# A change to a kernel

A Trainium2 kernel in raw Bass. Each change is traced through the code before it is run; then its result is given, and at the end why.

## The inputs

From the reference program:

~~~python
D_MODEL = 1024
BATCH = 1
SEQ = 256
DEPTH = 2
F32 = jnp.float32
EPS = 1e-6
MEM_LEN = 256
MAX_POS_OFFSET = 1024
SSM_WIDTH = 512
SSM_GROUP = 16
SSM_GROUPS = SSM_WIDTH // SSM_GROUP
SSM_STATE = 64
DT_MIN = 1e-3
DT_MAX = 1e-1
ATT_HEAD_DIM = 64
ATT_SLOTS = 4
DIL_PAIRS = ((128, 1), (512, 4), (2048, 16))
N_DIL = len(DIL_PAIRS)
ATT_HEADS = ATT_SLOTS * N_DIL
ATT_WIDTH = ATT_HEADS * ATT_HEAD_DIM
ATT_OUT = ATT_SLOTS * ATT_HEAD_DIM
BLOCK = 128
ROPE_THETA = 10000.0
X_HEADS = 4
X_HEAD_DIM = 128
X_WIDTH = X_HEADS * X_HEAD_DIM
N_BRANCH = 3
IN_COLS = SSM_WIDTH + 3 * ATT_WIDTH + X_WIDTH + N_BRANCH * D_MODEL
D_FF = 2816
N_EXPERTS = 8
TOP_K = 2
D_FF_EXPERT = 3584
N_DENSE = (DEPTH + 1) // 2
N_MOE = DEPTH // 2
kernel_name = 'hybrid_s5_dilated_memory_moe_block'
~~~

The reference program's inputs, by name, type and shape:

~~~text
x: float32 [1, 256, 1024]
mem: float32 [1, 256, 1024]
positions: int32 [1, 256]
norm_mix: float32 [2, 1024]
w_in: float32 [2, 1024, 6400]
ssm_a_re: float32 [2, 32, 64]
ssm_a_im: float32 [2, 32, 64]
ssm_log_dt: float32 [2, 32]
ssm_b_re: float32 [2, 32, 64, 16]
ssm_b_im: float32 [2, 32, 64, 16]
ssm_c_re: float32 [2, 32, 16, 64]
ssm_c_im: float32 [2, 32, 16, 64]
ssm_d: float32 [2, 512]
ssm_w_glu: float32 [2, 512, 1024]
w_ssm_out: float32 [2, 512, 1024]
att_q_norm: float32 [2, 64]
att_k_norm: float32 [2, 64]
w_att_out: float32 [2, 256, 1024]
norm_mem: float32 [2, 1024]
w_mem_kv: float32 [2, 1024, 1024]
mem_q_norm: float32 [2, 128]
mem_k_norm: float32 [2, 128]
w_mem_out: float32 [2, 512, 1024]
w_o: float32 [2, 1024, 1024]
norm_ffn: float32 [2, 1024]
ffn_w_gate: float32 [1, 1024, 2816]
ffn_w_up: float32 [1, 1024, 2816]
ffn_w_down: float32 [1, 2816, 1024]
moe_w_router: float32 [1, 1024, 8]
moe_w_gate: float32 [1, 8, 1024, 3584]
moe_w_up: float32 [1, 8, 1024, 3584]
moe_w_down: float32 [1, 8, 3584, 1024]
~~~

## The kernel

This version passes the check below. Parts that the changes do not touch are left out, as marked.

~~~python
import math
from contextlib import ExitStack
import numpy as np
import concourse.bass as bass
from concourse import mybir
F32 = mybir.dt.float32
F32R = mybir.dt.float32r
I32 = mybir.dt.int32
ALU = mybir.AluOpType
ACT = mybir.ActivationFunctionType
AX = mybir.AxisListType
P = 128
BANK = 512
# ... lines 14 to 21 left out
def decoder_trunk(nc, x_in, mem_in, positions, norm_mix, w_in, a_re, a_im, log_dt, b_re, b_im,
# ... lines 23 to 25 left out
    _, SEQ, D = x_in.shape
# ... lines 27 to 29 left out
    KD = D // P
# ... lines 31 to 51 left out
    FE = moe_gate.shape[3]
    assert SEQ == MEM == 2 * P and 2 * STATE == P and L == 2 and HD == 64 and XD == P
    TILE = 2048
    KT = TILE // BANK
    R = 3
# ... lines 57 to 64 left out
    CAP, GROUP = 3 * 32, 32
# ... lines 66 to 68 left out
    HALVES, BLOCK = 2 * NE, FE // 8
    WIDE = 4 * BLOCK
    RH, RD = KD + 3, 7
    DOWN_TILES = FE // 2 // (2 * P)
    HIDDEN = 2 * KD * HALVES - RD
    PLACE = [m % RH for m in range(HIDDEN)]
    ARRIVALS = [PLACE[:m + 1].count(PLACE[m]) for m in range(HIDDEN)]
    PRIOR = [max((i for i in range(m) if PLACE[i] == PLACE[m]), default=None) for m in range(HIDDEN)]
    def ring_index(n):
        return n if n < KD else n - RD
    def ring_tile(m):
        return m if m < KD else m + RD
    LANDED_USED = ring_tile(max(m for m in range(HIDDEN) if PLACE[m] < 3)) + 1
    assert BLOCK <= BANK and 2 * DOWN_TILES * 2 * P == FE and WIDE == 2 * DOWN_TILES * P
# ... lines 83 to 86 left out
    def sem(name):
        if name not in sems:
            sems[name] = ctx.enter_context(nc.semaphore(name))
        return sems[name]
    def buffers(stack):
        return lambda name, shape, dt=F32: stack.enter_context(nc.sbuf_tensor(name, shape, dt))
    with ctx:
        sb = buffers(ctx)
        ps = ctx.enter_context(nc.psum_tensor("ps", [P, 8, BANK], F32))
        def renamed(name, shape, dt):
            with ExitStack() as place:
                return place.enter_context(nc.sbuf_tensor(name, shape, dt))
        sb("edge", [P, 224])
        x = sb("x", [P, C, D])
        end_halves = renamed("end_halves", [P, 2, BANK], F32R)
        end_hi, end_lo = end_halves[:, 0], end_halves[:, 1]
        h_hi = renamed("h_hi", [P, C, D], F32R)
        in_hi = renamed("in_hi", [P, KD, SEQ], F32R)
        h = sb("h", [P, C, D])
# ... lines 106 to 113 left out
        with ExitStack() as idle_ring:
            aT_last = buffers(idle_ring)("aT_last", [P, 2, BANK], F32R)
            h_lo = buffers(idle_ring)("h_lo", [P, C, D], F32R)
# ... lines 117 to 121 left out
        before = sb("before", [P, P])
# ... lines 123 to 139 left out
        aT_end = renamed("aT_end", [P, 2 * DOWN_TILES, CAP], F32)
        memT = sb("memT", [P, KD, MEM])
        aT = renamed("aT", [P, 2 * DOWN_TILES, CAP], F32)
# ... lines 143 to 213 left out
        ring_d = renamed("ring_d", [P, RD, TILE], F32)
# ... lines 215 to 234 left out
        with ExitStack() as at_work:
            acts = buffers(at_work)("acts", [P, 3, BLOCK])
            y_rows = buffers(at_work)("y_rows", [P, D])
# ... lines 238 to 241 left out
        y_hi = fb("y_hi", [P, D], F32R)
        y_lo = fb("y_lo", [P, D], F32R)
        disp_plain = renamed("disp_plain", [P, C, 2, P], F32)
        disp = fb("disp", [P, C, 2, P], F32R)
        dispT = fb("dispT", [P, C * P], F32R)
        lg = fb("lg", [P, C, NE])
        cmp_ = fb("cmp", [P, 2, C, NE, NE])
        tie = fb("tie", [P, NE, NE])
        sel = fb("sel", [P, C, NE], F32R)
        rank = fb("rank", [P, C, NE])
        gate = fb("gate", [P, C, NE])
        slot_of = fb("slot_of", [P, C, NE + 1])
        rstat = fb("rstat", [P, 8])
        most = fb("most", [P, 1], I32)
        counts = fb("counts", [P, NE])
        place = fb("place", [P, SORTED])
        rank_at = fb("rank_at", [P, SORTED])
        at_place = fb("at_place", [P, SORTED, SORTED])
        order = fb("order", [P, SORTED])
        order_i = fb("order_i", [P, SORTED], I32)
        slot_at = fb("slot_at", [P, C, NE])
        gate_at = fb("gate_at", [P, C, NE])
        spill = fb("spill", [P, NE])
        ffn.close()
        TURNS = MOE_TILES // RM
        def groups(e):
            return 2 if e in SHORT else 3
        def slots(e):
            return GROUP * groups(e)
        def first_row(e):
            return 1 + sum(slots(i) for i in range(e))
        slot_rows = nc.dram_tensor("slot_rows", [first_row(NE - 1), D], F32).ap()
        landed = ring_h[:].rearrange("p r n -> p (r n)")[:, 0:2 * C * D].rearrange("p (i c d) -> p i c d", c=C, d=D)
        def by_rows(t):
            return t.rearrange("(c p) d -> p c d", p=P)
        def gathers_before(pair):
            return pair
        def combines_before(e):
            return e - (NE - 1)
        def down_place(n):
            return (n + 2) % RD
        def hidden_place(n):
            if KD <= n < KD + RD:
                r = down_place(n - KD)
                return ring_d[:, r, 0:WIDE], (full_d[r], 16 * EARLIER[r])
            m = ring_index(n)
            return hidden_tile(PLACE[m]), (full_h[PLACE[m]], 16 * ARRIVALS[m])
        def hidden_tile(k):
            if k >= KD:
                return (spare_place[:], memory_place[:], rows_place[:])[k - KD]
            return ring_h[:, k, :] if k < KD - 1 else hT[:].rearrange("p k t -> p (k t)")[:, 0:WIDE]
        def down_rounds(e):
# ... lines 294 to 299 stand in the diff
                       ((1, 0, 0), (1, 1, 2), (1, 1, 0), (1, 1, 1)))
        def taken_blocks(part):
            return range(part * KT, (part + 1) * KT)
        def last_rows_of(half):
            return slice(2 * GROUP * half, 2 * GROUP * (half + 1))
        def own_columns(e):
            return e % 3 * P
        def pair_at(h):
            return (h // 4 + 1, h % 2) if h % 4 in (2, 3) and h < HALVES - 4 else None
        def activations(h):
            return aT if h < HALVES - 1 else aT_end
        def by_quarters(t):
            return t.rearrange("p (b i j) -> p i b j", i=4, j=2 * GROUP)
        def expert_tile(p):
            return ring_e[:, p % RM, :] if p % RM < RM - 1 else hT[:].rearrange("p k t -> p (k t)")
        def flat(t):
            names = "abcd"[:len(t.shape) - 1]
            return t[:].rearrange(f"p {' '.join(names)} -> p ({' '.join(names)})")
        def spread(a, axis, n):
            a = a.unsqueeze(axis)
            shape = list(a.shape)
            shape[axis] = n
            return a.to_broadcast(shape)
        def gmask(c, g):
            o = NG * P * c + g * (c + 1) * P
            return mask[:, o:o + (c + 1) * P]
        ADD_BANKS = (3, 6, 7, 2)
        LOGIT_BANKS = (0, 1)
        ADD_BY_ROWS = ((0, 0), (0, 1), (1, 0), (1, 1))
        ADD_BY_HALVES = ((0, 0), (1, 0), (0, 1), (1, 1))
        TABLE_PIECES = ((0, 4), (4, NJ))
        def visit_groups(v):
            return range(4 * v, 4 * v + 4)
        def table(t, j0, j1):
            return t[:, j0:j1, :].rearrange("p j t -> p (j t)")
        sout = z[:, :, 0:SSM]
        xT = (xT_hi, xT_lo)
        inputs_split = (in_hi, xT_lo)
        memory = (xT_hi, mem_lo)
        gTs = (gT_hi, gT_lo)
        soT = (soT_hi, soT_lo)
        oatt = z[:, :, Q0:Q0 + SLOTS * HD]
        oT = (xT_hi[:, 0:2], xT_lo[:, 0:2])
        omem = z[:, :, MQ0:MQ0 + XW]
        omT = (xT_hi[:, KT:KT + XH], xT_lo[:, KT:KT + XH])
        sig = z[:, :, K0:K0 + SSM]
        merged = h
        b_raws = (z[:, 1, GATE0:GATE0 + 2 * NJ * GCH].rearrange("p (r j c) -> p r j c", r=2, j=NJ), b_raw_next[:])
        b_bars = (z[:, 1, GATE0 + 512:GATE0 + 512 + 2 * NJ * 2 * GCH].rearrange(
# ... lines 349 to 360 left out
        def mix_tiles(l):
# ... lines 362 to 370 left out
            t += [blocks(w_att_out[l], 0, 2, 0, D)]
# ... lines 372 to 437 left out
        full_h = [sem(f"expert_tile_arrived_{r}") for r in range(RH)]
        FIRST_PASS = [PLACE.count(r) for r in range(RH)]
        full_d = [*full, *up_full, sem("last_place_arrived")]
        MIXED = BASE[1] + MIX_TILES
        PAIRS = [MIX_TILES + i for i in range(4)] + [MIX_TILES + 3 * f - 1 + i for f in range(2, NF) for i in range(2)]
        EARLIER = [len(range(r, MIXED, R)) for r in range(R)] + [sum(n % R == r for n in PAIRS) for r in range(R)] + [0]
        EARLIER = [count + 1 for count in EARLIER]
# ... lines 445 to 452 left out
        def load_matrices(queue, l):
            s = lparams
            for r, w in enumerate((b_re, b_im)):
                queue.dma_start(b_raws[l][:, r], w[l].rearrange("(j g) p c -> (g p) j c", g=2)).then_inc(s, 16)
            for r, w in enumerate((c_re, c_im)):
# ... lines 458 to 461 left out
        def _(sp):
            def load(n, src, shift=0, blocks_=None, cols_=slice(None)):
                if n >= R:
                    i = n - R if n < BASE[1] + R else n - R - BASE[1]
                    if MIX_TILES <= i and n < BASE[1] + R:
                        sp.wait_ge(sem("lo_ready"), i - MIX_TILES + 1 + R * shift)
                    else:
                        name, count = USES[i]
                        sp.wait_ge(sem(name), count + (0 if n < BASE[1] + R else {"columns_done": COL_TILES}.get(name, MIDDLE)))
                v = ring[:, n % R, :].rearrange("p (k n) -> p k n", k=blocks_ or src.shape[1])
                sp.dma_start(v[:, :, cols_], src).then_inc(full[n % R], 16)
                return v
            sp.dma_start(h[:], mem_in[0].rearrange("(c p) d -> p c d", p=P)).then_inc(sem("mem_loaded"), 16)
            for i, g in enumerate((norm_mix, norm_mem, norm_ffn)):
                sp.dma_start(par_rows[i * L * KD:(i + 1) * L * KD, :], g.rearrange("l (k p) -> (l k) p", p=P)).then_inc(
                    sem("par_loaded"), 16)
            o = 3 * L * KD
            for g, n in ((ssm_d, L * KS), (g_mq, L), (g_mk, L)):
                sp.dma_start(par_rows[o:o + n, :], g.rearrange("l (k p) -> (l k) p", p=P)).then_inc(sem("par_loaded"), 16)
# ... lines 481 to 484 left out
            sp.dma_start(x[:], x_in[0].rearrange("(c p) d -> p c d", p=P)).then_inc(sem("x_loaded"), 16)
            load(2, mix_tiles(0)[2])
            sp.dma_start(pos_i[:], positions.rearrange("o (c p) -> p (o c)", p=P)).then_inc(sem("pos_loaded"), 16)
            for l in range(L):
                for i, src in enumerate(mix_tiles(l)):
                    if l > 0 or i >= R:
                        load(BASE[l] + i, src)
                if l == 0:
                    n0 = MIX_TILES
                    def load_pair(n, f, half, shift=0):
# ... lines 495 to 497 left out
                        v = load(n, gate, shift, KT, slice(0, 256))
                        sp.dma_start(v[:, :, 256:BANK], up).then_inc(up_full[n % R], 16)
                    def down_tile(f):
                        return ffn_down[0][bass.ds(f * 256, 256), :].rearrange("(k p) n -> p k n", p=P)
                    load_pair(n0, 0, 0)
                    load_pair(n0 + 1, 0, 1)
                    load_pair(n0 + 2, 1, 0)
                    load_pair(n0 + 3, 1, 1)
                    load(n0 + 4, down_tile(0))
                    with sp.Fori(2, NF) as f:
                        load_pair(n0 + 5, f, 0, f - 2)
                        load_pair(n0 + 6, f, 1, f - 2)
                        load(n0 + 7, down_tile(f - 1), f - 2)
                    load(n0 + 3 * NF - 1, down_tile(NF - 1))
            sp.dma_start(rt[:], router[0].rearrange("(k p) e -> p k e", p=P)).then_inc(sem("router_loaded"), 16)
            sp.wait_ge(sem("slot_used"), L * (UNITS + 2))
            sp.wait_ge(sem("probsT_ready"), L * UNITS)
            experts_at = list(range(FIXED))
            def load_order():
                sp.wait_ge(sem("routed"), 1)
                for i in range(SORTED):
                    experts_at.append(sp.value_load(order_i[0:1, i:i + 1], min_val=0, max_val=NE - 1))
            def load_hidden(n):
                in_ring = not KD <= n < KD + RD
                if in_ring and PRIOR[ring_index(n)] is not None:
                    sp.wait_ge(sem("hidden_tiles_used"), ring_tile(PRIOR[ring_index(n)]) + 1)
                elif n == KD - 1:
                    sp.wait_ge(sem("logits_done"), 1)
                elif n == KD:
                    sp.wait_ge(sem("merged_ready"), 2 * L)
                    sp.wait_ge(sem("mixer_hi_ready"), 2 * L * MIX_TILES)
                elif n == KD + RD - 2:
                    sp.wait_ge(sem("columns_done"), COL_TILES * L)
                t, k = n // (2 * KD), n % KD
                w, cols = (moe_gate, moe_up)[n // KD % 2], slice(t % 2 * WIDE, (t % 2 + 1) * WIDE)
                if t // 2 < FIXED:
                    src = w[0][t // 2, k * P:(k + 1) * P, cols]
                else:
                    src = w[0].rearrange("e k n -> (e k) n")[bass.ds(experts_at[t // 2] * D + k * P, P), cols]
                place, arrived = hidden_place(n)
                sp.dma_start(place, src).then_inc(arrived[0], 16)
            def load_down(n):
                if n >= RD:
                    sp.wait_ge(sem("down_tiles_used"), n - RD + 1)
                else:
                    sp.wait_ge(sem("hidden_tiles_used"), KD + n + 1)
                e, i = n // (2 * DOWN_TILES), n % (2 * DOWN_TILES)
                if e < FIXED:
                    src = moe_down[0][e, i * 2 * P:(i + 1) * 2 * P, :]
# ... lines 547 to 552 stand in the diff
                for i in ((0, 1, 2), (3, 4, 5, 6))[part]:
                    load_down(DOWN_TILES * h + i)
            FIRST_LOADS = (*range(KD - 1), *range(KD, KD + RD - 2), KD - 1, *range(KD + RD - 2, 2 * KD))
            for t in range(HALVES):
                if t == 2 * FIXED:
                    load_order()
                for n in FIRST_LOADS if t == 0 else range(2 * KD * t, 2 * KD * t + KD):
                    load_hidden(n)
                if t >= 1:
                    load_downs(t - 1, 0)
                    for n in range(2 * KD * t + KD, 2 * KD * (t + 1)):
                        load_hidden(n)
                    load_downs(t - 1, 1)
            for part in range(2):
                load_downs(HALVES - 1, part)
            def load_e(p, e, src):
                sp.wait_ge(sem("lo_ready"), FFN_TILES + MOE_TILES * e + p - RM + 1)
                v = expert_tile(p).rearrange("p (k n) -> p k n", n=src.shape[2])
                sp.dma_start(v, src).then_inc(full_h[p % RM], 16)
            def moe_src(e, f, i):
                w = (moe_gate, moe_gate, moe_up, moe_up)[i]
                src = w[0].rearrange("e k n -> (e k) n")[
                    bass.ds(e * D + (i % 2) * KT * P, KT * P), bass.ds(f * BANK, BANK)]
                return src.rearrange("(k p) n -> p k n", p=P)
            def moe_down_src(e, f, i):
                src = moe_down[0].rearrange("e k n -> (e k) n")[
                    bass.ds(e * FE + f * BANK + i * 2 * P, 2 * P), :]
                return src.rearrange("(k p) n -> p k n", p=P)
            def expert_loads(e, turn):
                for i in range(4):
                    load_e(i, turn, moe_src(e, 0, i))
                for f in range(1, NFE):
                    for i in range(4):
                        load_e(6 * f - 2 + i, turn, moe_src(e, f, i))
                    for i in range(2):
                        load_e(6 * f + 2 + i, turn, moe_down_src(e, f - 1, i))
                for i in range(2):
                    load_e(MOE_TILES - 2 + i, turn, moe_down_src(e, NFE - 1, i))
            rows_out = out[0].rearrange("(c p) d -> p c d", p=P)
            for half in range(2):
                o = slice(half * BANK, (half + 1) * BANK)
                sp.wait_ge(sem("added"), 3 + 2 * half)
                sp.dma_start(rows_out[:, :, o], x[:, :, o]).then_inc(sem("stored"), 16)
# ... lines 596 to 602 stand in the diff
                sp.wait_ge(sem("added"), 1 + 4 * combines_before(3 * NE))
                sp.dma_start(rows_out, x[:]).then_inc(sem("stored"), 16)
                sp.wait_ge(sem("stored"), 16 * 3)
            sp.wait_ge(sem("stored"), 16 * 2)
        @block.gpsimd
        def _(pool):
            built = sem("pool_chain")
            n = [0]
            def chain(ins):
                n[0] += 1
                ins.then_inc(built, 1)
                pool.wait_ge(built, n[0])
            def ssm_zeros(l):
                nc.gpsimd.memset(b_bars[l], 0.0)
                nc.gpsimd.memset(cT[:], 0.0).then_inc(sem("zeros_ready"), 1)
            def rotary_gains(l):
                for qk in range(2):
                    for r in range(2):
                        for half in range(2):
                            g = gqk[:, l, qk, half * 32:(half + 1) * 32]
                            last = nc.gpsimd.tensor_tensor(rgain[:, qk, r, :, half * 32:(half + 1) * 32], rope[:, r],
                                                           spread(g, 1, C), ALU.mult)
                last.then_inc(sem("rgain_ready"), 1)
            def second_input(l):
                if l == 0:
                    pool.wait_ge(sem("transposed_used"), batches_to(0, "ssm"))
                else:
                    pool.wait_ge(sem("next_batch_used"), 2)
                f_re, f_im, l_re, l_im = (spT[:, i, :] for i in (4, 5, 6, 7))
                g_re, g_im, p, q = (spT[:, i, :] for i in (8, 9, 10, 11))
                nc.gpsimd.tensor_tensor(p, l_re, f_re, ALU.mult)
                chain(nc.gpsimd.tensor_tensor(q, l_im, f_im, ALU.mult))
                nc.gpsimd.tensor_tensor(g_re, p, q, ALU.subtract)
                chain(nc.gpsimd.memset(b2_bars[l], 0.0))
                nc.gpsimd.tensor_tensor(p, l_re, f_im, ALU.mult)
                chain(nc.gpsimd.tensor_tensor(q, l_im, f_re, ALU.mult))
                chain(nc.gpsimd.tensor_tensor(g_im, p, q, ALU.add))
                pool.wait_ge(lparams, 16 * 6 * (l + 1))
                b_raw, (u, w) = b_raws[l], b2_tmps[l]
                g_re, g_im = spread(g_re, 2, GCH), spread(g_im, 2, GCH)
                for r, (p, q, op) in enumerate(((g_re, g_im, ALU.subtract), (g_im, g_re, ALU.add))):
                    nc.gpsimd.tensor_tensor(u, b_raw[:, 0], p, ALU.mult)
                    chain(nc.gpsimd.tensor_tensor(w, b_raw[:, 1], q, ALU.mult))
                    for g in range(2):
                        rows = slice(g * STATE, (g + 1) * STATE)
                        last = nc.gpsimd.tensor_tensor(b2_bars[l][rows, r, :, g * GCH:(g + 1) * GCH], u[rows], w[rows], op)
                    if r == 0:
                        chain(last)
# ... lines 651 to 695 left out
            for l in range(L):
                for qk, g in enumerate((g_q, g_k)):
                    pool.dma_start(gqk[:, l, qk, :], g[l:l + 1, :].to_broadcast([P, HD])).then_inc(params, 16)
            def rsqrt_mean(dst, src, count, of, done, eps=EPS):
                pool.wait_ge(*of)
                chain(nc.gpsimd.tensor_scalar(src, src, 1.0 / count, eps, ALU.mult, ALU.add))
                nc.gpsimd.tensor_tensor(dst, src, half_neg[:, 0:src.shape[1]], ALU.pow).then_inc(done, 1)
            rsqrt_mean(rs[:, 0:C], ss[:, 0:C], D, (sem("mem_squared"), 1), sem("mem_rs"))
            for l in range(L):
                if l == 0:
                    second_input(0)
                rsqrt_mean(rs[:, 2:2 + C], ss[:, 2:2 + C], D, (sem("x_squared"), 2 * l + 1), sem("x_rs"))
# ... lines 708 to 739 left out
                rsqrt_mean(rs[:, 2:2 + C], ss[:, 2:2 + C], D, (sem("x_squared"), 2 * l + 2), sem("x_rs"))
# ... lines 741 to 764 left out
        def _(pe):
# ... lines 766 to 829 left out
            def block_pairs(src, k0, k1, wait):
                for k in range(k0, k1, 2):
                    batch([src[:, c, (k + i) * P:(k + i + 1) * P] for i in range(2) for c in range(C)], wait)
# ... lines 833 to 835 left out
            def mixer(l):
# ... lines 837 to 895 left out
                def rotated_input(v):
# ... lines 897 to 902 left out
                    for r in range(2):
                        col = SEQ + r * HALF
                        for late in range(2):
                            for s, j in enumerate(visit_groups(v)):
# ... lines 907 to 922 left out
                def state_output(v):
# ... lines 924 to 927 left out
                    for m, by in enumerate((cT, cT2)):
                        for r in range(2):
                            for s, j in enumerate(visit_groups(v)):
# ... lines 931 to 950 left out
                def head_blocks(src, o, count, wait):
                    for i in range(0, count, 2):
                        batch([src[:, c, o + (i + d) * P:o + (i + d + 1) * P] for d in range(2) for c in range(C)], wait)
# ... lines 954 to 1077 left out
                w_hi, w_lo = split_weights(n + 2, D)
# ... lines 1079 to 1106 left out
            def dense():
# ... lines 1108 to 1124 left out
                def down(f, m, shift, first, end, between=None, lhs=(aT_hi, aT_lo)):
                    pe.wait_ge(sem("actT_ready"), f)
                    w_hi, w_lo = split_tile(m, D, shift)
# ... lines 1128 to 1177 left out
            def experts():
# ... lines 1179 to 1205 left out
                def gather(pair, half, bank=6, dispatches=3):
                    pe.wait_ge(sem("dispatch_ready"), pair + dispatches)
                    pe.wait_ge(sem("h_ready"), C + 1)
                    for k in range(half * KT, (half + 1) * KT):
                        o = ps[:, bank + k % KT // 2, k % 2 * 2 * P:(k % 2 + 1) * 2 * P]
                        for i, part_ in enumerate((h_hi, h_lo)):
# ... lines 1212 to 1234 left out
                def down(a, m, shift, first, end, between=None, lhs=(aT_hi, aT_lo), halves=False):
                    pe.wait_ge(sem("actT_ready"), a)
                    for i in range(2):
                        w_hi, w_lo = split_tile(m + i, D, shift)
# ... lines 1239 to 1255 left out
                def gather_rows(e):
                    pe.wait_ge(sem("dispatch_ready"), e // 2 + 2)
                    pe.wait_ge(sem("products_ready"), 1)
                    for half in range(2):
                        o = slice(half * BANK, (half + 1) * BANK)
                        for i, part_ in enumerate((h_hi, h_lo)):
# ... lines 1262 to 1265 left out
                def row_transposes(e, part):
                    for i, k in enumerate(taken_blocks(part)):
                        last = nc.tensor.transpose(ps[:, 6 + part, i * CAP:i * CAP + slots(e)],
                                                   xe[0:slots(e), k, 2 * P:3 * P],
                                                   ident[0:slots(e), 0:slots(e)])
                    return last
                def taken_transposes(e, part):
                    pe.wait_ge(sem("rows_taken"), e - FIXED + 2)
                    row_transposes(e, part).then_inc(sem("rows_transposed"), 1)
                hidden_tiles = [0]
                down_tiles = [0]
                def columns_product(h, banks):
                    e, own = h // 2, own_columns(h // 2)
                    for k in range(KD):
                        n = hidden_tiles[0]
                        hidden_tiles[0] += 1
                        if h == 0 and k % KT == 0:
                            pe.wait_ge(sem("xe_scaled"), k // KT + 1)
                        elif h == 2 * FIXED and k % KT == 0:
                            pe.wait_ge(sem("xe_taken"), k // KT + 2)
                        elif h > 2 * FIXED and h % 2 == 0 and k % KT == 0:
                            pe.wait_ge(sem("xe_scaled"), 2 * (e // 2) + k // KT + 1)
                        place, arrived = hidden_place(n)
                        pe.wait_ge(*arrived)
                        w = by_quarters(place)
                        for g in range(groups(e)):
                            for i in range(4):
                                last = nc.tensor.matmul(ps[GROUP * i:GROUP * (i + 1), banks + g, 0:BLOCK].rearrange(
                                                            "p (b j) -> p b j", j=2 * GROUP),
                                                        xe[:, k, own + GROUP * g:own + GROUP * (g + 1)],
                                                        w[:, i], start=k == 0, stop=k == KD - 1,
                                                        skip_group_check=True)
                        last.then_inc(sem("hidden_tiles_used"), 1)
                def gate_columns(h):
                    if h == 1:
                        pe.wait_ge(sem("gates_ready"), 1)
                    elif h > 1:
                        pe.wait_ge(sem("products_ready"), h)
                    columns_product(h, 0)
                def up_columns(h):
                    if h > 0:
                        pe.wait_ge(sem("gates_ready"), h + 1)
                    columns_product(h, 4 if h == 0 else 0)
                def down_columns(h, part):
                    e = h // 2
                    pe.wait_ge(sem("aT_ready"), h + 1)
                    if h % 2 == 0 and part == 0 and e > 0:
                        pe.wait_ge(sem("y_taken"), e)
                    for i in ((0, 1, 2), (3, 4, 5, 6))[part]:
                        n = down_tiles[0]
                        down_tiles[0] += 1
                        first, end = n % (2 * DOWN_TILES) == 0, n % (2 * DOWN_TILES) == 2 * DOWN_TILES - 1
# ... lines 1318 to 1331 stand in the diff
                    pe.wait_ge(sem("dispatch_ready"), NE // 2 + 2)
                    for half in range(2):
                        for c in range(C):
                            col = (half * C + c) * P
                            last = nc.tensor.transpose(ps[:, 2, col:col + P], disp_plain[:, c, half, :], ident[:])
                    last.then_inc(sem("dispatchT_done"), 1)
                def last_combine():
                    pe.wait_ge(sem("dispatchT_ready"), 1)
                    for c, half in ADD_BY_HALVES:
                        if (c, half) == (0, 0):
                            pe.wait_ge(sem("y_half_ready"), 1)
                        elif (c, half) == (0, 1):
                            pe.wait_ge(sem("y_ready"), 1)
                        o = ps[:, ADD_BANKS[2 * c + half], :]
                        d = slice(half * BANK, (half + 1) * BANK)
                        t = last_dispT[:, half, c * P:(c + 1) * P]
                        nc.tensor.matmul(o, t, y_hi[:, d], start=True, stop=False)
                        nc.tensor.matmul(o, t, y_lo[:, d], start=False, stop=True).then_inc(sem("combined"), 1)
                def first_pass():
                    first_gather()
                    for h in range(HALVES):
                        gate_columns(h)
                        if h == 1:
                            gather_rows(FIXED)
                        if pair_at(h) is not None:
                            pair, half = pair_at(h)
                            if (pair, half) == (1, 0):
                                pe.wait_ge(sem("xe_taken"), 3)
                            else:
                                pe.wait_ge(sem("xe_scaled"), 2 * pair + half)
                            gather(pair, half, dispatches=2)
                        if h > 0:
                            down_columns(h - 1, 0)
                        up_columns(h)
                        if h == 1:
                            for part in range(2):
                                taken_transposes(FIXED, part)
                        if h > 0:
                            down_columns(h - 1, 1)
                    last_dispatch()
                    down_columns(HALVES - 1, 0)
                    down_columns(HALVES - 1, 1)
                    last_combine()
                def expert(pair, odd, last_one):
                    e = 2 * pair + odd - NE
                    ci = combines_before(2 * pair + odd)
                    a0 = NF + NFE * e
                    s0 = MOE_TILES * e
# ... lines 1380 to 1383 left out
                    for c in range(C):
                        last = nc.tensor.transpose(ps[:, 3, c * P:(c + 1) * P], disp_plain[:, c, odd, :], ident[:])
# ... lines 1386 to 1396 left out
                    ahead_ = odd and not last_one
# ... lines 1398 to 1417 left out
                def first_gather():
                    pe.wait_ge(sem("dispatch_ready"), 1)
                    pe.wait_ge(sem("h_hi_ready"), C)
                    for half in range(2):
                        o = slice(half * BANK, (half + 1) * BANK)
                        for i, part_ in enumerate((h_hi, h_lo)):
# ... lines 1424 to 1453 left out
        def _(act):
            emptied = [0]
            cols = [0]
            def from_batch(moves):
                act.wait_ge(sem("transposed"), emptied[0] + 1)
                for dst, src, scale in moves(ps[:, 4 + emptied[0] % 4, :]):
                    last = nc.scalar.activation(dst, src, ACT.Copy, scale=scale)
# ... lines 1461 to 1496 left out
            def sum_squares(slot, src, done, junk=h):
                for c in range(C):
                    last = nc.scalar.activation(junk[:, c, 0:D], src[:, c, :], ACT.Square,
# ... lines 1500 to 1516 left out
            def tables(l, pieces=range(2)):
                for piece in pieces:
                    j0, j1 = TABLE_PIECES[piece]
                    act.wait_ge(sem("phase_ready"), 2 * l + piece + 1)
# ... lines 1521 to 1523 left out
            def mixer(l):
# ... lines 1525 to 1630 left out
                def head_squares(src, o, dim, heads, sums, scrap, rows=range(C)):
                    for c in rows:
                        for hd in range(heads):
                            last = nc.scalar.activation(scrap(c, hd), src[:, c, o + hd * dim:o + (hd + 1) * dim],
# ... lines 1635 to 1770 left out
                def branch_gate(b, done):
                    o = slice(GATE0 + b * D, GATE0 + (b + 1) * D)
# ... lines 1773 to 1799 left out
            def hi_part(src, src_full, m, shift, after=True, up=None):
# ... lines 1801 to 1805 left out
                nc.scalar.activation(hi[:, m % H, :], src, ACT.Copy).then_inc(sem("hi_ready"), 1)
            def dense():
# ... lines 1808 to 1855 left out
                def from_next_batch(moves):
                    next_batches[0] += 1
                    act.wait_ge(sem("next_batch_done"), next_batches[0])
                    for dst, src, scale in moves(ps[:, 3, :]):
                        last = nc.scalar.activation(dst, src, ACT.Copy, scale=scale)
# ... lines 1861 to 1884 left out
            def experts():
                def split(p, e):
                    hi_part(expert_tile(p), (full_h[p % RM], 16 * (FIRST_PASS[p % RM] + TURNS * e + p // RM + 1)), FFN_TILES + p,
                            MOE_TILES * e)
                nc.scalar.activation(before_r[:], before[:], ACT.Copy)
                nc.scalar.activation(ones_r[:], ones[:], ACT.Copy).then_inc(sem("places_operands_ready"), 1)
                def half_squares(half):
                    o = slice(half * BANK, (half + 1) * BANK)
                    for c in range(C):
                        last = nc.scalar.activation(h[:, c, o], x[:, c, o], ACT.Square,
                                                    accum_out=ss[:, 2 * half + c:2 * half + c + 1])
                    return last
                for q in range(0, KT, 2):
                    from_batch(pairs(hT, q, lambda k: gains[:, 2, 1, k:k + 1]))
                act.wait_ge(sem("x_half_ready"), L)
                half_squares(0)
                for q in range(KT, KD, 2):
                    from_batch(pairs(hT, q, lambda k: gains[:, 2, 1, k:k + 1]))
                act.wait_ge(sem("x_last_parts"), 2)
                half_squares(1).then_inc(sem("x_squared"), 1)
                act.wait_ge(sem("x_rs"), 2 * L)
                for c in range(C):
                    nc.scalar.activation(h_hi[:, c, :], x[:, c, :], ACT.Copy, scale=rs[:, 2 + c:3 + c]).then_inc(
                        sem("h_hi_ready"), 1)
                act.wait_ge(sem("logits_ready"), 1)
                for c in range(C):
                    last = nc.scalar.activation(lg[:, c, :], lg[:, c, :], ACT.Exp, scale=rs[:, 2 + c:3 + c])
                last.then_inc(sem("routes_exp"), 1)
                def gathered_high(pair, odd, half):
                    k = slice(half * KT, (half + 1) * KT)
                    act.wait_ge(sem("xe_scaled"), 2 * gathers_before(pair) + 1 + half)
                    nc.scalar.activation(xe_hi[:, k], xe[:, k, odd * P:(odd + 1) * P], ACT.Copy).then_inc(
                        sem("xe_hi_ready"), 1)
                def gate_silu(h):
                    act.wait_ge(sem("hidden_tiles_used"), 2 * KD * h + KD)
                    if h > 0:
                        act.wait_ge(sem("products_ready"), h)
                    n = groups(h // 2)
                    nc.scalar.activation(gates[:, 0:n], ps[:, 0:n, 0:BLOCK], ACT.Silu).then_inc(sem("gates_ready"), 1)
                def take_rows(e, part):
                    act.wait_ge(sem("rows_transposed"), 2 * (e - FIXED) + part + 1)
                    own = own_columns(e)
                    for i, k in enumerate(taken_blocks(part)):
                        last = nc.scalar.activation(xe[:, k, own:own + slots(e)],
                                                    ps[:, 6 + part, i * CAP:i * CAP + slots(e)], ACT.Copy,
                                                    scale=gains[:, 2, 1, k:k + 1])
                    last.then_inc(sem("xe_taken"), 1)
                def last_rows():
                    act.wait_ge(sem("dispatchT_done"), 1)
# ... lines 1934 to 1941 stand in the diff
                    act.wait_ge(sem("rows_gathered"), 2)
                    nc.scalar.activation(xe[0:slots(0), KT:KD, 2 * P:3 * P],
                                         ps[0:slots(0), 7, :].rearrange("p (k j) -> p k j", j=P), ACT.Copy).then_inc(
                        sem("xe_taken"), 1)
                    for h in range(HALVES):
                        gate_silu(h)
                        if h == 1:
                            for part in range(2):
                                take_rows(FIXED, part)
                    last_rows()
                def expert(pair, odd, last_one):
                    e = 2 * pair + odd - NE
                    ci = combines_before(2 * pair + odd)
                    a0 = NF + NFE * e
                    s0 = MOE_TILES * e
                    M = FFN_TILES
                    def silu(a, gate_done):
                        act.wait_ge(sem("split_used"), gate_done)
                        act.wait_ge(sem("act_ready"), a)
                        nc.scalar.activation(gate_act[:], ps[:, 0, :], ACT.Silu).then_inc(sem("silu_done"), 1)
                    def act_hi(a, down_done, dst=aT_hi):
                        act.wait_ge(sem("actT_done"), a)
                        act.wait_ge(sem("split_used"), down_done)
                        nc.scalar.activation(dst[:, 0:BANK], ps[:, 2, :], ACT.Copy).then_inc(sem("aT_hi_ready"), 1)
                    split(3, e)
                    silu(a0, M + s0 + 2)
                    for f in range(1, NFE):
                        p = 6 * f - 2
                        for i in range(4):
                            split(p + i, e)
                        act_hi(a0 + f, M + s0 + p)
                        split(p + 4, e)
                        silu(a0 + f, M + s0 + p + 2)
                        split(p + 5, e)
                    split(MOE_TILES - 2, e)
                    act_hi(a0 + NFE, M + s0 + 1, last_hi)
                    split(MOE_TILES - 1, e)
                    if not last_one:
                        act.wait_ge(sem("split_used"), M + s0 + MOE_TILES - 4)
                        for half in range(2):
                            gathered_high(pair + odd, 1 - odd, half)
                        for i in range(2):
                            split(i, e + 1)
                    act.wait_ge(sem("added"), 4 * ci + 1)
                    rest = slice(0, D)
                    if last_one:
                        rest = slice(BANK, D)
                        act.wait_ge(sem("y_half_done"), e // NE + 1)
                        nc.scalar.activation(y_hi[:, 0:BANK], ps[:, 4, :], ACT.Copy).then_inc(
# ... lines 1991 to 2016 left out
        def _(dve):
# ... lines 2018 to 2033 left out
            def weights_low(l, count=1):
                for _ in range(count):
# ... lines 2036 to 2038 left out
                    for half, o in enumerate(TILE_HALVES):
# ... lines 2040 to 2068 left out
            def scale_rows(dst, src, r0):
                for c in range(C):
                    last = V.tensor_scalar(dst[:, c, :], src[:, c, :], rs[:, r0 + c:r0 + c + 1], None, ALU.mult)
# ... lines 2072 to 2085 left out
            def constants():
                dve.wait_ge(sem("consts_ready"), 1)
                V.tensor_copy(ramp[:], ramp_i[:])
                for c in range(C):
                    for i, g in enumerate((1, 2)):
# ... lines 2091 to 2133 left out
            def state_matrices(l):
# ... lines 2135 to 2142 left out
                for r, (p, q, op) in enumerate(((f_re, f_im, ALU.subtract), (f_im, f_re, ALU.add))):
# ... lines 2144 to 2204 left out
            def ssm(l):
                if l > 0:
                    weights_low(l)
                for v in range(NV):
# ... lines 2209 to 2227 left out
                    for s, j in enumerate(visit_groups(v)):
# ... lines 2229 to 2251 left out
            def attention_inputs(l):
# ... lines 2253 to 2257 left out
                def rotate(i, rows=range(C)):
# ... lines 2259 to 2261 left out
                    for c in rows:
                        if l == 0 and i == 0:
                            dve.wait_ge(sem("queries_normed"), c + 1)
                        for r, t in enumerate((a, b)):
# ... lines 2266 to 2290 left out
                if l == 0:
                    for c, done_ in enumerate(("first_keys_ready", "qk_ready")):
# ... lines 2293 to 2361 left out
            def gate_of(b, half):
                return z[:, :, GATE0 + b * D + half * BANK:GATE0 + b * D + (half + 1) * BANK]
# ... lines 2364 to 2387 left out
            def last_residual():
                pair = 2 * (cols[0] % 2)
                dve.wait_ge(sem("first_rows_mixed"), 1)
                V.tensor_tensor(x[:, 0, BANK:D], ps[:, pair, :], x[:, 0, BANK:D], ALU.add)
                dve.wait_ge(sem("columns_done"), cols[0] + 1)
                for q in range(2):
                    o = slice(q * BANK // 2, (q + 1) * BANK // 2)
                    xo = x[:, 1, BANK:D][:, o]
# ... lines 2396 to 2423 left out
            def lo_part(src, m, shift):
                dve.wait_ge(sem("hi_ready"), m + 1 + shift)
                last = V.tensor_tensor(lo[:, m % H, :], src, hi[:, m % H, :].bitcast(F32), ALU.subtract)
# ... lines 2427 to 2615 left out
            def experts():
# ... lines 2617 to 2628 left out
                def gathered_low(e, odd, half):
                    k = slice(half * KT, (half + 1) * KT)
                    dve.wait_ge(sem("xe_hi_ready"), 2 * e + 1 + half)
                    V.tensor_tensor(xe_lo[:, k], xe[:, k, odd * P:(odd + 1) * P], xe_hi[:, k].bitcast(F32),
# ... lines 2633 to 2635 left out
                def add_rows(e_here, e, order=ADD_BY_ROWS, by=gate):
                    ci = combines_before(e)
                    dve.wait_ge(sem("added"), 4 * ci + 1)
                    for i, (c, half) in enumerate(order):
# ... lines 2640 to 2644 left out
                def product(h):
# ... lines 2646 to 2656 left out
                    if 0 < h < HALVES - 1:
                        dve.wait_ge(sem("down_tiles_used"), DOWN_TILES * h)
                    V.transpose(activations(h)[:].rearrange("p b (g s) -> p g b s", g=3)[:, 0:n],
                                acts[:, 0:n].rearrange("p g (b j) -> p g b j", j=GROUP)).then_inc(sem("aT_ready"), 1)
                def expert_rows(e):
                    dve.wait_ge(sem("down_tiles_used"), 2 * DOWN_TILES * (e + 1))
                    dve.wait_ge(sem("rows_stored"), 16 * (e + 1))
                    third = slice(2 * GROUP, 3 * GROUP)
                    for half in range(2):
                        o = slice(half * BANK, (half + 1) * BANK)
                        even, odd = (slice(GROUP * q, GROUP * (q + 1)) for q in (
                            down_quarter(half, 2, 0), down_quarter(half, 2, 1)))
                        if groups(e) == 3:
                            chain(V.tensor_copy(y_rows[even, o], ps[odd, 4 + half, :]))
# ... lines 2671 to 2673 left out
                        else:
                            for g in range(2):
                                q = down_quarter(1, g, 0)
# ... lines 2677 to 2701 left out
                def last_rows():
                    y = ps[:, 4:6, :].rearrange("p b n -> p (b n)")
                    for half, (high, low) in enumerate((("y_half_hi_ready", "y_half_ready"), ("y_hi_ready", "y_ready"))):
# ... lines 2705 to 2725 left out
                def first_pass():
# ... lines 2727 to 2738 left out
                    for h in range(HALVES):
                        e, odd = h // 2, h % 2
                        if odd == 0 and e % 2 == 1 and e < NE - 1:
# ... lines 2742 to 2746 left out
                        if h == HALVES - 2:
                            last_dispatch()
                        product(h)
                        if odd == 0 and e > 0:
# ... lines 2751 to 2754 left out
                def expert(e_here, pair, odd, first_one, last_one):
                    e = 2 * pair + odd - NE
                    ci = combines_before(2 * pair + odd)
# ... lines 2758 to 2761 left out
                    if not first_one:
                        add_rows(e_here - 1, 2 * pair + odd - 1)
# ... lines 2764 to 2768 left out
                    ahead_ = odd and not last_one
# ... lines 2770 to 2785 left out
                    if not last_one:
                        for half in range(2):
                            gathered_low(e + 1, 1 - odd, half)
                        for i in range(2):
                            split(i, e + 1)
                    rest = slice(0, D)
                    y = ps[:, 4:6, :].rearrange("p b n -> p (b n)")
                    if last_one:
                        rest = slice(BANK, D)
# ... lines 2795 to 2800 left out
                    if last_one:
                        add_rows(e_here, 2 * pair + odd, ADD_BY_HALVES)
# ... lines 2803 to 2859 left out
~~~

## The check

Each version is built for the chip and then run in the instruction-level simulator with its race detector on. The run must end, and the outputs must be finite and agree with the reference within bounds. A version can fail by a data race, a semaphore race, a deadlock, NaN or inf, wrong values, a read of memory that it has not written, or a refusal by the build. The simulator fills memory that was never written with NaN and refuses most reads of bytes that still belong to an earlier tile.

## Change 1, to the kernel above

~~~diff
--- before.py
+++ after.py
@@ -294,6 +294,9 @@
             return DOWN_ROUNDS if groups(e) == 3 else SHORT_ROUNDS
         def down_quarter(n, group, odd):
             return (3, 1)[n] if odd and group == 2 else (group + 2 * n) % 4
+        LAST_PIECES = ((0, slice(0, D)), (1, slice(0, BANK)), (1, slice(BANK, D)))
+        LAST_ROUNDS = (((0, 0, 0), (0, 0, 1), (0, 1, 0), (0, 1, 1)),
+                       ((1, 0, 0), (1, 0, 1)), ((1, 1, 0), (1, 1, 1)))
         SHORT_ROUNDS = tuple(tuple((odd, half, g) for half in range(2) for g in range(2)) for odd in range(2))
         DOWN_ROUNDS = (((0, 0, 0), (0, 0, 1), (0, 0, 2), (0, 1, 1)),
                        ((0, 1, 2), (1, 0, 1), (0, 1, 0), (1, 0, 2)),
@@ -547,6 +550,11 @@
                 else:
                     src = moe_down[0].rearrange("e k n -> (e k) n")[bass.ds(experts_at[e] * FE + i * 2 * P, 2 * P), :]
                 src = src.rearrange("(p k) n -> p k n", k=2)
+                if n == DOWN_TILES * HALVES - 1:
+                    for odd, o in LAST_PIECES:
+                        sp.dma_start(ring_d[:, down_place(n), :].rearrange("p (k n) -> p k n", n=D)[:, odd, o],
+                                     src[:, odd, o]).then_inc(full_d[down_place(n)], 16)
+                    return
                 r = down_place(n)
                 sp.dma_start(ring_d[:, r, :].rearrange("p (k n) -> p k n", n=D), src).then_inc(full_d[r], 16)
             def load_downs(h, part):
@@ -596,7 +604,7 @@
             sp.wait_ge(sem("routed"), 1)
             busiest = sp.value_load(most[0:1, 0:1])
             with sp.If(busiest > CAP):
-                sp.wait_ge(sem("down_tiles_used"), DOWN_TILES * HALVES)
+                sp.wait_ge(sem("down_tiles_used"), DOWN_TILES * HALVES + 1)
                 for again in range(2):
                     with sp.Fori(0, NE) as e:
                         expert_loads(e, e + NE * again)
@@ -1318,14 +1326,21 @@
                         r = down_place(n)
                         pe.wait_ge(full_d[r], 16 * (EARLIER[r] + n // RD + 1))
                         w = ring_d[:, r, :].rearrange("p (k n) -> p k n", n=D)
-                        for round_ in down_rounds(e):
+                        final = n == DOWN_TILES * HALVES - 1
+                        for piece, round_ in enumerate(LAST_ROUNDS if final else down_rounds(e)):
+                            if final and piece > 0:
+                                pe.wait_ge(full_d[r], 16 * (EARLIER[r] + n // RD + 1 + piece))
                             for q, (odd, half, g) in enumerate(round_):
+                                if final:
+                                    q = down_quarter(half, g, odd)
                                 only = g == 2
                                 last = nc.tensor.matmul(ps[GROUP * q:GROUP * (q + 1), 4 + half, :],
                                                         activations(h)[:, 2 * i + odd, GROUP * g:GROUP * (g + 1)],
                                                         w[:, odd, half * BANK:(half + 1) * BANK],
                                                         start=first and (only or odd == 0),
                                                         stop=end and (only or odd == 1), skip_group_check=True)
+                            if final and piece == 1:
+                                last.then_inc(sem("down_tiles_used"), 1)
                         last.then_inc(sem("down_tiles_used"), 1)
                 def last_dispatch():
                     pe.wait_ge(sem("products_ready"), HALVES)
@@ -1934,8 +1949,8 @@
                     act.wait_ge(sem("aT_ready"), HALVES)
                     nc.scalar.activation(flat(last_dispT), ps[:, 2, :], ACT.Copy).then_inc(sem("dispatchT_ready"), 1)
                     act.wait_ge(sem("rows_stored"), 16 * NE)
-                    act.wait_ge(sem("down_tiles_used"), DOWN_TILES * HALVES)
                     for half, done in enumerate(("y_half_hi_ready", "y_hi_ready")):
+                        act.wait_ge(sem("down_tiles_used"), DOWN_TILES * HALVES + half)
                         o, r = slice(half * BANK, (half + 1) * BANK), last_rows_of(half)
                         nc.scalar.activation(y_hi[r, o], ps[r, 4 + half, :], ACT.Copy).then_inc(sem(done), 1)
                 def first_pass():
~~~

### Trace

1. The hunks in order.
 - Constants: `LAST_PIECES` (three column pieces of a down tile) and `LAST_ROUNDS` (three rounds of `(odd, half, g)`).
 - `load_down`: the last tile becomes three DMAs into one `ring_d` place, each adding 16 to `full_d[down_place(n)]`.
 - SP fallback: the wait on `down_tiles_used` rises by 1.
 - `down_columns`: the last tile runs `LAST_ROUNDS`, waits before each piece, takes `q` from `down_quarter`, and adds an extra increment of `down_tiles_used` after piece 1. It writes PSUM banks 4 and 5.
 - ACT `last_rows`: one wait on `down_tiles_used` becomes two, 112 + `half`.

2. The numbers. `FE` is 3584 (`D_FF_EXPERT`), so `DOWN_TILES = FE // 2 // (2 * P)` = 7, `HALVES` = 16, `RD` = 7. The final tile is n = 111: h = 15, `part` 1, i = 6 of `(3, 4, 5, 6)`. `e = n // 14` = 7 and the tile index in the expert is 13. The place is (111 + 2) % 7 = 1, so its semaphore is `full_d[1]`, which is `full[1]`.

3. Are the pieces the right bytes? The view `"p (k n) -> p k n", n=D` is [128, 2, 1024]. Piece 0 is k = 0 with all 1024 columns; piece 1 is k = 1, columns 0..511; piece 2 is k = 1, columns 512..1023. They are disjoint and cover the 2048 floats of the place. `src[:, odd, o]` has the same [128, 1024] or [128, 512] shape. The names are bound in the kernel body before the engine functions run.

4. May the pieces overwrite a tile still in use? The wait is `n - RD + 1` = 105 on `down_tiles_used`, met after tile 104, which held place 1 ((104 + 2) % 7 = 1). It stands ahead of all three DMAs on SP, so the write after read is covered.

5. Do the rounds compute the same sums? `last_rows_of` gives 64 rows per half, so expert 7 has two groups, and its earlier rounds are `SHORT_ROUNDS`. There q runs 0, 1, 2, 3 for (half, g) = (0,0), (0,1), (1,0), (1,1). In the new rounds `down_quarter(half, g, odd)` gives `(g + 2 * half) % 4` for g < 2: again 0, 1, 2, 3. Without that line pieces 1 and 2 would both start at q = 0; with it the quarters are right. `first` is false at index 13, so `start` is false, and `stop` falls on `odd == 1` once per quarter. All eight matmuls occur once.

6. Count of `down_tiles_used`. Tiles 0..110 give 111. Piece 1 adds one (112) and the trailing increment adds one (113). `last` at piece 1 is the half 0, g = 1 matmul, and matmuls complete in program order, so 112 means that bank 4 is finished. ACT half 0 waits 112 and half 1 waits 113. SP's fallback waits 113. `load_down` waits at most 105, `product` at most 7 * 14 = 98. No printed wait is left unreachable.

7. Does ACT now collide with PE in PSUM? At 112 ACT reads `ps[0:64, 4, :]`, while piece 2 writes `ps[64:128, 5, :]`. Both the bank and the quadrants differ. The half 1 read of bank 5 waits for 113. PE then goes to `last_combine`, whose banks are 3, 6, 7 and 2. DVE's part of `last_rows` is left out, but its semaphore pair names `y_half_hi_ready` and `y_hi_ready`, which ACT still signals per half. Whether `y_hi` shares bytes with a live operand cannot be formed from the printed allocations.

8. Now the arrival waits. With B = `EARLIER[1]`, earlier down tiles at place 1 are n = 6, 13, ..., 104, and those bring the count to 16 * (B + 15). PE's first wait on the final tile is 16 * (B + 111 // 7 + 1) = 16 * (B + 16), then + 16 for piece 1, then + 32 for piece 2. The total of three pieces is 16 * (B + 18), so the last wait can be met and nothing hangs here.

9. Does 16 * (B + 16) prove that piece 0 landed? SP issues the three starts one after another:
 `for odd, o in LAST_PIECES: sp.dma_start(...).then_inc(full_d[down_place(n)], 16)`
 There is no wait between them, so all three are in flight on one semaphore. The Trainium skill's page on DMA bandwidth and descriptors says that an increment of 16 is up to sixteen separate +1 writes from engines that finish independently, and that when two DMAs in flight share a semaphore a wait for the first multiple of 16 can pass on the later one's early completions. It says also that completion is not FIFO per issuing engine.

10. A concrete schedule. Piece 0 has landed on 12 engines, piece 1, half as large, on 4 of the faster ones. The count is 16 * (B + 15) + 16 = 16 * (B + 16). PE passes the first wait and streams `w[:, 0, ...]` while four engines' partitions of piece 0 still hold tile 104. The second wait, 16 * (B + 17), is open to pieces 1 and 2 alike. Only the third, which needs all 48, is sound.

11. Could another line order the pieces? A PE wait cannot hold SP back, and no semaphore is waited on by SP inside the loop. The Trainium skill says that one queue's descriptors start in order on an SDMA engine, but that a later data descriptor may finish its write before an earlier one. Elsewhere one tile's two DMAs are kept apart: `load` increments `full[n % R]` and `load_pair` sends the second half to `up_full[n % R]`. Ordinary down tiles at one place are separated by `down_tiles_used`. Nothing closes the suspicion: two intermediate waits can each be met by different increments.

12. Remaining places. The descriptor counts are small, the destination is fp32 SBUF, and the fallback's `load_e` signals `full_h`, so the extra 32 on `full[1]` disturbs no later printed count.

13. Ranking. Rounds, quarters, PSUM banks and the 112/113 counts hold. The one fault is the three unordered DMAs on `full_d[1]` with waits between their totals. The same fault permits an early read of `ring_d`, but the ambiguous wait comes ahead of that read. The forecast is a semaphore race reported at the final tile's arrival waits. The doubt is whether the detector treats one queue's DMAs as completing in order.

Verdict before the run: it fails with a semaphore race (chance of passing: 20 in 100).

### Result

The version failed with a semaphore race.

~~~text
SemaphoreRace: PE (I-12127) waits for semaphore $101 tile_arrived_1 >= 880, which can be met by SP (I-2214) (incremented it to 880) and also by SP (I-2224) (incremented it to 912): on hardware the wait may pass after either.
~~~

## Trying a fix

Steps 9 and 10 found it. With B = 39, PE's 880 is 16 * (B + 16), piece 0's total on `tile_arrived_1`; SP's 912 is piece 2's. Pieces 1 and 2 need other semaphores: hidden places 9 and 10, fully awaited before SP sees 105 tiles used.

~~~diff
--- before.py
+++ after.py
@@ -296,4 +296,10 @@
             return (3, 1)[n] if odd and group == 2 else (group + 2 * n) % 4
         LAST_PIECES = ((0, slice(0, D)), (1, slice(0, BANK)), (1, slice(BANK, D)))
+        def piece_arrival(piece):
+            if piece == 0:
+                n = DOWN_TILES * HALVES - 1
+                r = down_place(n)
+                return full_d[r], 16 * (EARLIER[r] + n // RD + 1)
+            return full_h[RH - piece], 16 * (FIRST_PASS[RH - piece] + 1)
         LAST_ROUNDS = (((0, 0, 0), (0, 0, 1), (0, 1, 0), (0, 1, 1)),
                        ((1, 0, 0), (1, 0, 1)), ((1, 1, 0), (1, 1, 1)))
@@ -552,7 +558,7 @@
                 src = src.rearrange("(p k) n -> p k n", k=2)
                 if n == DOWN_TILES * HALVES - 1:
-                    for odd, o in LAST_PIECES:
+                    for piece, (odd, o) in enumerate(LAST_PIECES):
                         sp.dma_start(ring_d[:, down_place(n), :].rearrange("p (k n) -> p k n", n=D)[:, odd, o],
-                                     src[:, odd, o]).then_inc(full_d[down_place(n)], 16)
+                                     src[:, odd, o]).then_inc(piece_arrival(piece)[0], 16)
                     return
                 r = down_place(n)
@@ -1330,5 +1336,5 @@
                         for piece, round_ in enumerate(LAST_ROUNDS if final else down_rounds(e)):
                             if final and piece > 0:
-                                pe.wait_ge(full_d[r], 16 * (EARLIER[r] + n // RD + 1 + piece))
+                                pe.wait_ge(*piece_arrival(piece))
                             for q, (odd, half, g) in enumerate(round_):
                                 if final:
~~~

Each piece now has its own semaphore. SP's wait for 105 follows PE's `up_columns(15)`, so every hidden arrival wait precedes the reuse. The new totals are 16 * (`FIRST_PASS` + 1). The fallback indexes `full_h` by `p % RM`, where `RM` likely divides 42 and stays below 9. Left-out uses of places 9 and 10, or a left-out overlap of `y_hi` with a live operand, remain the risks. Chance of passing: 82 in 100.

The patched version passed the check.

The run confirms that separate semaphores for the three pieces remove the race; it was not run on a chip. The patch cures the fault and keeps the three-piece load and the early half 0, giving up no overlap. It reuses `full_h[10]` and `full_h[9]`; that no left-out line uses them in another way cannot be read from the printed code. The forecast's reading of `RM` rests on left-out lines, and whether the fallback ran is not shown. No printed line shows another place to mend.

## Why change 1 failed

The deciding rule is on the skill's DMA page: each 16 is posted as separate increments, and two DMAs in flight on one semaphore can fill each other's count. The kernel before the change sent one DMA per down tile, and `down_tiles_used` kept successive tiles of a place apart. On a chip PE could multiply tile 104's leftover bytes; that was not run, but the same page reports stale partitions from this pattern.

The trace in hindsight. The forecast was right, and steps 9 and 10 decided it. The result settles step 13's doubt: the checker does not take DMAs of one queue as completing in order. Step 7 left DVE's part of `last_rows` and the bytes of `y_hi` open, and step 5 inferred expert 7's two groups from `last_rows_of`. The failing run did not test them; the patched version keeps those lines and passed, though no run tested them alone.

To carry over. When one load is split into several DMAs so that its consumer can start early, check that each piece the consumer waits for separately has its own semaphore, or that a wait separates the pieces. A wait between the totals of pieces in flight together proves no particular piece has landed.
